# Gated linear attention layer, then hybrid attention layer with routed experts

A Trainium2 kernel in Tile, and a series of changes to it. Each change is traced through the code, then its result is given.

The kernel runs a gated linear attention layer with a convolutional FFN, then a second layer that mixes attention, a delta-rule branch and 32 routed experts taken in 16 pairs. Dense products go through `linA_` and `linB_`, generators that stream weight tiles in, split them into high and low parts and issue three matmuls per block with `mm3`; `linA_` accumulates in the four banks of `pm`, while short-lived results rotate through the four banks of `ps`. In the expert loop each pair runs `gate_up`, `gather` and `down`, and `combine` adds every pair's output into the four `yps` banks, which stay open to the end. Tile tracks reads and writes of tiles and sets the semaphores, while `tc.issue_after` adds ordering edges on one engine. Slots of one tag are granted in the order in which the code first writes the tiles.

## The inputs

The reference program's inputs, by name, type and shape:

~~~text
x: float32 [1, 256, 1024]
l0_norm1: float32 [1024]
l0_gla_w_in: float32 [1024, 3088]
l0_gla_w_alpha_up: float32 [16, 512]
l0_gla_b_alpha: float32 [512]
l0_gla_out_norm: float32 [1024]
l0_gla_w_out: float32 [1024, 1024]
l0_norm2: float32 [1024]
l0_ffn_w_up: float32 [1024, 5632]
l0_ffn_conv_w: float32 [3, 5632]
l0_ffn_conv_b: float32 [5632]
l0_ffn_w_down: float32 [2816, 1024]
l1_norm1: float32 [1024]
l1_rwkv_mu: float32 [6, 1024]
l1_rwkv_w_rkv: float32 [3, 1024, 1024]
l1_rwkv_w0: float32 [1024]
l1_rwkv_w1: float32 [1024, 64]
l1_rwkv_w2: float32 [64, 1024]
l1_rwkv_a0: float32 [1024]
l1_rwkv_a1: float32 [1024, 64]
l1_rwkv_a2: float32 [64, 1024]
l1_rwkv_g1: float32 [1024, 128]
l1_rwkv_g2: float32 [128, 1024]
l1_rwkv_k_k: float32 [1024]
l1_rwkv_k_a: float32 [1024]
l1_rwkv_r_k: float32 [1024]
l1_rwkv_gn_g: float32 [1024]
l1_rwkv_gn_b: float32 [1024]
l1_rwkv_w_out: float32 [1024, 1024]
l1_norm2: float32 [1024]
l1_ffn_w_up: float32 [1024, 5632]
l1_ffn_conv_w: float32 [3, 5632]
l1_ffn_conv_b: float32 [5632]
l1_ffn_w_down: float32 [2816, 1024]
l2_norm1: float32 [1024]
l2_sb_w_qkv: float32 [1024, 3072]
l2_sb_w_out: float32 [1024, 1024]
l2_norm2: float32 [1024]
l2_ffn_w_up: float32 [1024, 5632]
l2_ffn_conv_w: float32 [3, 5632]
l2_ffn_conv_b: float32 [5632]
l2_ffn_w_down: float32 [2816, 1024]
l3_norm1: float32 [1024]
l3_ml_w_in: float32 [1024, 3080]
l3_ml_b_if: float32 [8]
l3_ml_out_norm: float32 [1024]
l3_ml_w_out: float32 [1024, 1024]
l3_norm2: float32 [1024]
l3_ffn_w_up: float32 [1024, 5632]
l3_ffn_conv_w: float32 [3, 5632]
l3_ffn_conv_b: float32 [5632]
l3_ffn_w_down: float32 [2816, 1024]
final_norm: float32 [1024]
c_2: float32 [1, 1024]
w_ada_2: float32 [1, 1024, 6144]
b_ada_2: float32 [1, 6144]
w_in_2: float32 [1, 1024, 8024]
kv_norm_g_2: float32 [1, 256]
w_uk_2: float32 [1, 8, 256, 128]
w_uv_2: float32 [1, 8, 256, 128]
conv_w_2: float32 [1, 4, 3072]
a_log_2: float32 [1, 8]
dt_bias_2: float32 [1, 8]
dn_norm_g_2: float32 [1, 128]
w_br_att_2: float32 [1, 1024, 1024]
w_br_dn_2: float32 [1, 1024, 1024]
w_out_2: float32 [1, 1024, 1024]
w_route_grp_2: float32 [1, 1024, 4]
w_route_exp_2: float32 [1, 1024, 32]
w_gate_2: float32 [1, 32, 1024, 512]
w_up_2: float32 [1, 32, 1024, 512]
w_down_2: float32 [1, 32, 512, 1024]
ln_g_2: float32 [1, 2, 1024]
ln_b_2: float32 [1, 2, 1024]
~~~

## The kernel

This version passes the check below. Parts that the changes do not touch are left out, as marked.

~~~python
import itertools
from contextlib import ExitStack
import numpy as np
import concourse.bass as bass
import concourse.tile as tile
from concourse import mybir
F32 = mybir.dt.float32
F32R = mybir.dt.float32r
I32 = mybir.dt.int32
AF = mybir.ActivationFunctionType
ALU = mybir.AluOpType
AX = mybir.AxisListType.X
PSUM = bass.MemoryType.PSUM
DRAM = bass.MemoryType.DRAM
T, D = 256, 1024
FF = 2816
NE = 32
CAP = 64
NRAW, NHI, NLO = 6, 4, 4
N_WO, N_UP, DN_ADA = 5, 4, range(18)
BIG = 1e30
ALPHA = float(2.0 ** 0.25)
ATT_SCALE = 128.0 ** -0.5
IDX_SCALE = (8.0 ** -0.5) * (64.0 ** -0.5)
C_COLS = {}
# ... lines 26 to 56 left out
CONST = constants()
N_KEEP = C_COLS["u16"][0]
V_SIZES = [("gcw", 66), ("ucw", 66), ("gcb", 22), ("ucb", 22), ("cvw", 96), ("c", 8), ("bada", 48), ("fn", 8), ("lg", 8),
           ("lb", 8)]
V_COLS = {}
# ... lines 62 to 65 left out
V_N = _o
R_NAMES = ["norm1", "out_norm", "norm2", "ln_g1", "ln_b1"]
R_N = len(R_NAMES) * 1024
S_SIZES = [("kvg", 256), ("dng", 128), ("alog", 8), ("dtb", 8)]
S_COLS = {}
# ... lines 71 to 74 left out
S_N = _o
def build(tc, I, out, dbg=None):
    nc = tc.nc
    with ExitStack() as ctx:
        _build(ctx, tc, nc, I, out, dbg or {})
def _build(ctx, tc, nc, I, out, dbg):
    pe, act, dve, pool = nc.tensor, nc.scalar, nc.vector, nc.gpsimd
    keep = ctx.enter_context(tc.tile_pool(name="keep", bufs=1))
    wp = ctx.enter_context(tc.tile_pool(name="wp", bufs=3))
    resp = ctx.enter_context(tc.tile_pool(name="resp", bufs=2))
    xsp = ctx.enter_context(tc.tile_pool(name="xsp", bufs=1))
    smp = ctx.enter_context(tc.tile_pool(name="smp", bufs=4))
    pm = ctx.enter_context(tc.tile_pool(name="pm", bufs=4, space=PSUM))
    ps = ctx.enter_context(tc.tile_pool(name="ps", bufs=4, space=PSUM))
    dp = ctx.enter_context(tc.tile_pool(name="dp", bufs=1, space=DRAM))
    def tap(name, ap):
        if name in dbg:
            nc.sync.dma_start(out=dbg[name], in_=ap)
    def bank(pool_=None, name="bank"):
        p = ps if pool_ is None else pool_
        return p.tile([128, 512], F32, tag="b", name=name)
    xres = resp.tile([128, 2, 1024], F32, tag="res", name="xres")
    cst = keep.tile([128, N_KEEP], F32, name="cst")
    rstk = ExitStack()
    rp = rstk.enter_context(tc.tile_pool(name="early", bufs=1, side="right", reuse_waits="tile"))
    cst2 = rp.tile([128, CONST.shape[1] - N_KEEP], F32, name="cst2")
    junks = ExitStack()
    junkp = junks.enter_context(tc.tile_pool(name="junkp", bufs=2, side="right", reuse_waits="tile"))
    adas = ExitStack()
    adap = adas.enter_context(tc.tile_pool(name="ada", bufs=1))
    gla = ExitStack()
    gp = gla.enter_context(tc.tile_pool(reuse_waits="tile", name="gla", bufs=1))
    def g4(shape, name):
        return gp.tile([128] + list(shape), F32, tag="g4", name=name, bufs=8)
# ... lines 109 to 115 left out
    mhalf = keep.tile([128, 32], F32, name="mhalf")
    pool.memset(mhalf, -0.5)
    vec = rp.tile([128, V_N], F32, name="vec")
    svec = rp.tile([128, S_N], F32, name="svec")
    def C(n):
        o, s = C_COLS[n]
        return cst[:, o:o + s] if o < N_KEEP else cst2[:, o - N_KEEP:o - N_KEEP + s]
    def V(n):
        o, s = V_COLS[n]
        return vec[:, o:o + s]
    def SV(n):
        o, s = S_COLS[n]
        return svec[:, o:o + s]
    ident = C("ident")
    def row(n, pl, eng=None, **kw):
        r = pl.tile([128, 1024], F32, name="row_" + n, **kw)
        i = R_NAMES.index(n)
        (eng or pool).dma_start(out=r, in_=I["rows"][i * 1024:(i + 1) * 1024].partition_broadcast(128))
        return r
    lo_last, hi_last, raw_last = [None], [None], [None]
    pins = []
    def wload(src, kn, cn):
        raw = wp.tile([128, kn, cn], F32, tag="raw", name="raw", bufs=NRAW)
        raw_last[0] = nc.sync.dma_start(out=raw, in_=src).ins
        lo = wp.tile([128, kn, cn], F32R, tag="lo", name="wlo", bufs=NLO)
        hi = wp.tile([128, kn, cn], F32R, tag="hi", name="whi", bufs=NHI)
# ... lines 142 to 147 left out
        return hi, lo
    def kslice(w, k0, kn, c0, cn):
        return w[k0 * 128:(k0 + kn) * 128, c0:c0 + cn].rearrange("(k p) n -> p k n", p=128)
    mm_last = [None]
    def mm3(o, ah, al, bh, bl, start, stop, **kw):
        pe.matmul(o, lhsT=ah, rhs=bh, start=start, stop=False, **kw)
        pe.matmul(o, lhsT=ah, rhs=bl, start=False, stop=False, **kw)
        mm_last[0] = pe.matmul(o, lhsT=al, rhs=bh, start=False, stop=stop, **kw).ins
    def linB_(xs, w, c0, ncols, sink):
        xh, xl = xs
        for ct in range(-(-ncols // 256)):
# ... lines 159 to 169 left out
    def linA_(xs, w, K, c0, sink, head=1, tail=1, fine=1):
        xh, xl = xs
        KT = K // 128
        for ct in range(2):
            p = [bank(pm) for _ in range(2)]
            def part(tb, k0, kn, hi, lo, cs=slice(0, 512)):
                ts = slice(tb * 128, (tb + 1) * 128)
                for k in range(kn):
                    kk = k0 + k
                    mm3(p[tb][:, cs], xh[:, kk, ts], xl[:, kk, ts], hi[:, k, cs], lo[:, k, cs], kk == 0, kk == KT - 1, skip_group_check=fine > 1)
            held = []
            tiles = [(k0, 2) for k0 in range(0, KT, 2)]
            for i, (k0, kn) in enumerate(tiles):
                held.append((k0, kn) + wload(kslice(w, k0, kn, c0 + ct * 512, 512), kn, 512))
                last = i == len(tiles) - 1
                if not last and (i < head - 1 and ct == 0 or i >= len(tiles) - tail and ct == 1):
                    yield
                    continue
                n = fine if last and ct == 1 else 1
                for tb in range(2):
                    for c in range(n):
                        cs = slice(c * 512 // n, (c + 1) * 512 // n)
                        for t in held:
                            part(tb, *t, cs)
                        if last and fine == 1:
                            sink(ct, tb, p[tb])
                        elif last:
                            sink(ct * 512 + cs.start, tb, p[tb][:, cs])
                held = []
                yield
    def turns(*gens):
        gens = list(gens)
        while gens:
            for g in list(gens):
                try:
                    next(g)
                    yield
                except StopIteration:
                    gens.remove(g)
    def run(*gens):
        for _ in turns(*gens):
            pass
    def linA(*a, **k):
        run(linA_(*a, **k))
    def linB(*a, **k):
        run(linB_(*a, **k))
    def xtile(slot, dt=F32, name="xt", shape=(8, 256)):
        return xsp.tile([128] + list(shape), dt, tag=f"x{slot}", name=name)
    def split_pair(h, l):
        return xtile(h, F32R, "xh"), xtile(l, F32R, "xl")
    def tsplit_block(src, tb, xs, scale=1.0, kqs=(0, 1)):
        xh, xl = xs
        for kq in kqs:
            p = bank()
            pv = p.rearrange("p (k t) -> p k t", k=4)
            for k in range(4):
                kk = kq * 4 + k
                pe.transpose(pv[:, k], src[:, kk * 128:(kk + 1) * 128], ident)
            oh = xh[:, kq * 4:kq * 4 + 4, tb * 128:(tb + 1) * 128]
            ol = xl[:, kq * 4:kq * 4 + 4, tb * 128:(tb + 1) * 128]
            ia = act.activation(out=oh, in_=pv, func=AF.Copy, scale=scale)
            iv = dve.scalar_tensor_tensor(out=ol, in0=pv, scalar=scale, in1=oh.bitcast(F32), op0=ALU.mult,
                                          op1=ALU.subtract)
        return ia.ins, iv.ins
    pow_last = [None]
    def rsqrt(ms, eps, n):
        a = smp.tile([128, n], F32, tag="rs_a", name="rs_a")
        r = smp.tile([128, n], F32, tag="rs_r", name="rs_r")
        dve.tensor_scalar(out=a, in0=ms, scalar1=eps, scalar2=None, op0=ALU.add)
        pool.tensor_tensor(out=r, in0=a, in1=mhalf[:, :n], op=ALU.pow)
        return r
    def junk():
        return junkp.tile([128, 516], F32, tag="junk", name="junk")
    def rms_stat(src, n, scale):
        if n <= 512:
            ms = smp.tile([128, 1], F32, tag="ms", name="ms")
            act.activation(out=junk()[:, :n], in_=src, func=AF.Square, scale=scale, accum_out=ms)
            return rsqrt(ms, 1e-6, 1)
        m2 = smp.tile([128, 2], F32, tag="ms2", name="ms2")
        for i in range(2):
            half_stat(m2, i, src[:, i * 512:(i + 1) * 512])
        return half_rms(m2)
    def half_stat(m2, i, src):
        act.activation(out=junk()[:, :512], in_=src, func=AF.Square, scale=1 / 32.0, accum_out=m2[:, i:i + 1])
    def half_rms(m2):
        a = smp.tile([128, 1], F32, tag="rs_a1", name="rs_a1")
        r = smp.tile([128, 1], F32, tag="rs_r1", name="rs_r1")
        dve.scalar_tensor_tensor(out=a, in0=m2[:, 0:1], scalar=1e-6, in1=m2[:, 1:2], op0=ALU.add, op1=ALU.add)
        pow_last[0] = pool.tensor_tensor(out=r, in0=a, in1=mhalf[:, :1], op=ALU.pow).ins
        return r
    xs1 = split_pair(0, 1)
    def norm_split(src, g, tmp, tb, xs, r):
        for c in range(2):
            cs = slice(c * 512, (c + 1) * 512)
            dve.scalar_tensor_tensor(out=tmp[:, cs], in0=src[:, cs], scalar=r, in1=g[c], op0=ALU.mult, op1=ALU.mult)
        return tsplit_block(tmp, tb, xs)
    n1h = n1[:, 0:512], n1[:, 512:1024]
    va = gp.tile([128, 2, 1024], F32, name="va")
    def sink_v(ct, tb, p):
        act.activation(out=va[:, tb, ct * 512:(ct + 1) * 512], in_=p, func=AF.Copy)
    gv = linA_(xs1, I["l0_gla_w_in"], 1024, 1024, sink_v, head=2)
    r1 = rms_stat(xres[:, 0], 1024, 1 / 32.0), rms_stat(xres[:, 1], 1024, 1 / 32.0)
    for tb in range(2):
        ia, iv = norm_split(xres[:, tb], n1h, g4([1024], "xn"), tb, xs1, r1[tb])
        next(gv)
    with tc.issue_after(pow_last[0]):
        pool.dma_start(out=vec, in_=I["vec"])
        pool.dma_start(out=cst[:, 128:], in_=I["cst"][:, 128:N_KEEP])
        pool.dma_start(out=cst2, in_=I["cst"][:, N_KEEP:])
        pool.dma_start(out=svec, in_=I["svec"].partition_broadcast(128))
    condT = adap.tile([128, 8], F32, name="condT")
    ada_acc = {}
    modT = adap.tile([128, 6, 8], F32, name="modT")
    def ada(m, kk):
        raw = wp.tile([128, 1024], F32, tag="raw", name="raw_a", bufs=NRAW)
        nc.sync.dma_start(out=raw, in_=I["w_ada_2"][0][kk * 128:(kk + 1) * 128, m * 1024:(m + 1) * 1024])
        if kk == 0:
            ada_acc[m] = adap.tile([128, 1024], F32, tag="ada", name="ada_acc")
        acc = ada_acc[m]
        with tc.issue_after(lo_last[0]):
            cs = condT[:, kk:kk + 1]
            if kk == 0:
# ... lines 292 to 310 left out
    def adas_():
        while ada_todo:
            ada(*ada_todo.pop(0))
            yield
    ada_gen = adas_()
    def ada_with(g):
        for _ in g:
            next(ada_gen, None)
            yield
    rowscr = dp.tile([9, 1024], F32, name="rowscr")
    ro = adap.tile([128, 9, 8], F32, name="ro")
    gbt = keep.tile([128, 2, 8], F32, name="gbt")
    sh1_, sc1_, gt1_, sh2_, sc2_, gt2_ = (modT[:, m] for m in range(6))
    def rows_out(n0, n):
        p = bank()
        pe.transpose(p[0:n * 8, 0:128], ro[:, n0:n0 + n].rearrange("p n j -> p (n j)"), ident)
        oT = adap.tile([n * 8, 128], F32, name=f"oT{n0}")
        dve.tensor_copy(out=oT, in_=p[0:n * 8, 0:128])
        pool.dma_start(out=rowscr[n0:n0 + n].rearrange("n (j c) -> (n j) c", j=8), in_=oT)
    def rows_a():
        dve.scalar_tensor_tensor(out=ro[:, 0], in0=sc1_, scalar=1.0, in1=V("fn"), op0=ALU.add, op1=ALU.mult)
        dve.tensor_scalar(out=ro[:, 1], in0=V("fn"), scalar1=ALPHA, scalar2=None, op0=ALU.mult)
        dve.tensor_copy(out=ro[:, 2], in_=sh1_)
        rows_out(0, 3)
# ... lines 335 to 344 left out
    def spread(src, n, ct, p=None):
        more, p = p is not None, bank() if p is None else p
        for j in range(4):
            r = n * 8 + ct * 4 + j
            pe.matmul(p[:, j * 128:(j + 1) * 128], lhsT=ident[0:src.shape[0], r:r + 1].to_broadcast([src.shape[0], 128]), rhs=src,
                      start=not more or j == 0, stop=not more, skip_group_check=more)
        return p
    def spread_to(out, src, n):
        for ct in range(2):
            act.activation(out=out[:, ct * 512:(ct + 1) * 512], in_=spread(src, n, ct), func=AF.Copy)
        return out
    def scrow(src, name, pl, **kw):
        r = pl.tile([128, 1024], F32, name=name, **kw)
        pool.dma_start(out=r, in_=src.partition_broadcast(128))
        return r
    with gla:
        w = I["l0_gla_w_in"]
        wup = gp.tile([17, 512], F32, name="wup")
        with tc.issue_after(pow_last[0]):
            pool.dma_start(out=wup, in_=I["wup"])
            onorm = row("out_norm", gp)
        al = gp.tile([32, 256], F32, name="al")
# ... lines 367 to 369 left out
        def sink_q(ct, p):
            act.activation(out=qT[:, ct * 2:ct * 2 + 2], in_=p, func=AF.Copy, scale=128.0 ** -0.5)
        def sink_k(ct, p):
            hs = slice(ct * 2, ct * 2 + 2)
            act.activation(out=kT[:, hs], in_=p, func=AF.Copy)
            for t in (en, ed):
                dve.tensor_tensor(out=t[:, hs], in0=t[:, hs], in1=kT[:, hs], op=ALU.mult)
        def sink_r(ct, tb, p):
            s = slice(ct * 512, (ct + 1) * 512)
            g = gp.tile([128, 512], F32, tag="gr", name="gr", bufs=2)
            act.activation(out=g, in_=p, func=AF.Silu)
            dve.tensor_tensor(out=og[tb][:, s], in0=og[tb][:, s], in1=g, op=ALU.mult)
            if ct == 0:
                tsplit_block(og[tb], tb, xs2, kqs=(0,))
        run(gv)
        with tc.issue_after(hi_last[0]):
            act.activation(out=condT, in_=V("c"), func=AF.Silu)
        linB(xs1, I["wal"], 0, 128, lambda ct, p: dve.tensor_copy(out=al[0:16], in_=p[0:16, 0]))
# ... lines 388 to 390 left out
        for tb in range(2):
            pe.matmul(pl[tb], lhsT=al[0:17, tb * 128:(tb + 1) * 128], rhs=wup, start=True, stop=True)
            act.activation(out=a[:, tb], in_=pl[tb], func=AF.Abs)
        act.activation(out=a, in_=a, func=AF.Exp, scale=-1.0)
        act.activation(out=a, in_=a, func=AF.Ln, bias=1.0)
        for tb in range(2):
            dve.scalar_tensor_tensor(out=la[:, tb], in0=pl[tb], scalar=0.0, in1=a[:, tb], op0=ALU.min, op1=ALU.subtract)
        run(ada_with(linB_(xs1, w, 0, 512, sink_q)))
        cum = g4([4, 256], "cum")
        for hp in range(2):
# ... lines 401 to 411 left out
        act.activation(out=eb, in_=cum, func=AF.Exp)
        act.activation(out=en, in_=cum, func=AF.Exp, scale=-1.0)
        cumc = cum.rearrange("p h (c t) -> p (h c) t", c=4)
        dve.tensor_tensor(out=ed.rearrange("p h (c t) -> p (h c) t", c=4),
# ... lines 416 to 418 left out
        dve.tensor_tensor(out=qd, in0=qT, in1=eb, op=ALU.mult)
        run(ada_with(linB_(xs1, w, 512, 512, sink_k)))
        ki, ke = en, ed
        xs2 = split_pair(2, 3)
        gr = ada_with(linA_(xs1, w, 1024, 2048, sink_r))
        for _ in range(GR):
            next(gr)
        after = mm_last[0]
        scT = g4([2, 4, 128], "scT")
        ket = g4([2, 4, 128], "ket")
        for tb in range(2):
            ts = slice(tb * 128, (tb + 1) * 128)
            p = bank()
            pv = p.rearrange("p (h t) -> p h t", h=4)
            for h in range(4):
                with tc.issue_after(after):
                    pe.matmul(pv[:, h], lhsT=ki[:, h, ts], rhs=qd[:, h, ts], start=True, stop=True)
            dve.tensor_tensor(out=scT[:, tb], in0=pv, in1=C("u")[:, None, :].to_broadcast([128, 4, 128]), op=ALU.mult)
            p = bank()
            pv = p.rearrange("p (h t) -> p h t", h=4)
            for h in range(4):
                with tc.issue_after(after):
                    pe.transpose(pv[:, h], ke[:, h, ts], ident)
            act.activation(out=ket[:, tb], in_=pv, func=AF.Copy)
        for _ in range(GR2):
            next(gr)
        after = mm_last[0]
        S = [None] * 4
        og = []
        for tb in range(2):
            og.append(g4([1024], "og"))
            for h in range(4):
                vs = slice(h * 256, (h + 1) * 256)
                o = bank()[:, 0:256]
                with tc.issue_after(after):
                    pe.matmul(o, lhsT=scT[:, tb, h], rhs=va[:, tb, vs], start=True, stop=False, skip_group_check=True)
                for half in range(2):
                    n = tb * 2 + half
                    rs = slice(half * 64, half * 64 + 64)
                    if n > 0:
                        pe.matmul(o[rs], lhsT=qd[:, h, n * 64:(n + 1) * 64], rhs=S[h], start=False, stop=True,
                                  skip_group_check=True)
                    if n < 3:
                        sp = bank()[:, 0:256]
                        pe.matmul(sp, lhsT=ket[rs, tb, h], rhs=va[rs, tb, vs], start=True, stop=True)
                        sn = gp.tile([128, 256], F32, tag=f"S{h}", name=f"S{h}", bufs=2)
                        if n == 0:
# ... lines 466 to 470 left out
                r = rms_stat(o, 256, 1 / 16.0)
                dve.scalar_tensor_tensor(out=og[tb][:, vs], in0=o, scalar=r, in1=onorm[:, vs], op0=ALU.mult, op1=ALU.mult)
        run(gr)
        for tb in range(2):
            tsplit_block(og[tb], tb, xs2, kqs=(1,))
    x1 = resp.tile([128, 2, 1024], F32, tag="res", name="x1")
    def sink_res(xin, xout, m2, more=None):
        def f(ct, tb, p):
            s = slice(ct * 512, (ct + 1) * 512)
            dve.tensor_tensor(out=xout[:, tb, s], in0=p, in1=xin[:, tb, s], op=ALU.add)
            half_stat(m2[tb], ct, xout[:, tb, s])
            if more:
                more(tb, s)
        return f
    def ms2s():
        return [smp.tile([128, 2], F32, tag="ms2", name="ms2") for _ in range(2)]
    m2x1 = ms2s()
    scr = [[dp.tile([8 * 16512], F32, name=f"scr{i}{hg}") for hg in range(2)] for i in range(2)]
    xs3 = split_pair(0, 1)
    hst = ExitStack()
    hp_ = hst.enter_context(tc.tile_pool(reuse_waits="tile", name="hrow", bufs=1))
    with tc.tile_pool(reuse_waits="tile", name="ffn", bufs=2) as fp:
        n2 = row("norm2", fp, bufs=1)
        xn2 = [fp.tile([128, 1024], F32, tag="xn", name="xn2") for _ in range(2)]
        def gained(tb, s):
            if s.start == 0:
                dve.tensor_tensor(out=xn2[tb][:, s], in0=x1[:, tb, s], in1=n2[:, s], op=ALU.mult)
        go = linA_(xs2, I["l0_gla_w_out"], 1024, 0, sink_res(xres, x1, m2x1, gained), tail=TA)
        run(ada_with(itertools.islice(go, N_WO)))
        run(go)
        tap("x1", x1)
        r2 = [half_rms(m2x1[tb]) for tb in range(2)]
        c0, c1 = slice(0, 512), slice(512, 1024)
        for tb in range(2):
            xn = xn2[tb]
            act.activation(out=xn[:, c0], in_=xn[:, c0], func=AF.Identity, scale=r2[tb])
            dve.scalar_tensor_tensor(out=xn[:, c1], in0=x1[:, tb, c1], scalar=r2[tb], in1=n2[:, c1], op0=ALU.mult, op1=ALU.mult)
            ia, iv = tsplit_block(xn, tb, xs3)
        pins += [(), ()] + [(ia, iv)] * FP_
        zt = junk()
        with tc.issue_after(pow_last[0]):
            pool.memset(zt, 0.0)
            for hg in range(2):
                for i in range(2):
                    pool.dma_start(out=scr[1][hg].rearrange("(i p x) -> i p x", i=2, p=128)[i], in_=zt)
        hh = fp.tile([128, 22, 256], F32R, name="hh", bufs=1)
        hl = fp.tile([128, 22, 256], F32R, name="hl", bufs=1)
        w = I["l0_ffn_w_up"]
        with tc.issue_after(iv):
            rows_a()
        sc1 = scrow(rowscr[0], "sc1", hp_)
        x2r = scrow(rowscr[1], "x2r", hp_)
        sh1 = scrow(rowscr[2], "sh1", hp_)
        def conv(p, c, ch, cw, cb, o):
            wv = V(cw).rearrange("p (j c) -> p j c", j=3)
            act.activation(out=o, in_=p[:, c], func=AF.Identity, scale=wv[:, 2, ch:ch + 1], bias=V(cb)[:, ch:ch + 1])
            dve.scalar_tensor_tensor(out=o[:, 1:], in0=p[:, c, :255], scalar=wv[:, 1, ch:ch + 1], in1=o[:, 1:],
                                     op0=ALU.mult, op1=ALU.add)
            dve.scalar_tensor_tensor(out=o[:, 2:], in0=p[:, c, :254], scalar=wv[:, 0, ch:ch + 1], in1=o[:, 2:],
                                     op0=ALU.mult, op1=ALU.add)
        for i in range(11):
            gu = {}
            def sink(nm, cw, cb):
                def f(ct, p):
                    o = fp.tile([128, 2, 256], F32, tag=nm, name=nm)
                    for c in range(2):
                        conv(p, c, i * 2 + c, cw, cb, o[:, c])
                    gu[nm] = o
                return f
            linB(xs3, w, i * 256, 256, sink("g", "gcw", "gcb"))
            linB(xs3, w, FF + i * 256, 256, sink("u", "ucw", "ucb"))
            if i % 4 < N_UP:
                next(ada_gen, None)
            g, u = gu["g"], gu["u"]
            act.activation(out=g, in_=g, func=AF.Silu)
# ... lines 546 to 548 left out
        xp = resp.tile([128, 2, 1024], F32, tag="res", name="xp")
        h1 = [fp.tile([128, 1024], F32, tag="xn", name=f"h1{i}") for i in range(2)]
        m2xp = ms2s()
        def scaled(tb, s):
            dve.tensor_tensor(out=h1[tb][:, s], in0=xp[:, tb, s], in1=sc1[:, s], op=ALU.mult)
        gd = linA_((hh, hl), I["l0_ffn_w_down"], FF, 0, sink_res(x1, xp, m2xp, scaled), tail=TB)
        for i in range(22):
            next(gd)
            if i in DN_ADA:
                next(ada_gen, None)
        if len(ada_todo):
            print("LEFT", len(ada_todo))
        run(ada_gen)
        with tc.issue_after(lo_last[0]):
            rows_b()
        run(gd)
        xsh = split_pair(2, 3)
        w = I["w_in_2"][0]
        rx = [half_rms(m2xp[tb]) for tb in range(2)]
        for tb in range(2):
            h = h1[tb]
            for c in range(2):
                s = slice(c * 512, (c + 1) * 512)
                dve.scalar_tensor_tensor(out=h[:, s], in0=h[:, s], scalar=rx[tb], in1=sh1[:, s], op0=ALU.mult, op1=ALU.add)
            ia, iv = tsplit_block(h, tb, xsh)
        pins += [()] * ZH + [(ia, iv)] * ZP_
    tap("xp", xp)
    h4 = lambda p: p.rearrange("p (h t) -> p h t", h=4)
    def sink_z(ct, tb, p):
        zv = ytok[tb].rearrange("p (h t) -> p h t", h=8)[:, ct * 4:ct * 4 + 4]
        act.activation(out=zv, in_=h4(p), func=AF.Silu)
        pool.tensor_tensor(out=zv, in0=zv, in1=SV("dng")[:, None, :].to_broadcast([128, 4, 128]), op=ALU.mult)
    gz = linA_(xsh, w, 1024, 4952, sink_z, head=ZH)
    for _ in range(ZH):
        next(gz)
    x2 = xp
    with tc.issue_after(lo_last[0]):
        for tb in range(2):
            dve.scalar_tensor_tensor(out=x2[:, tb], in0=xp[:, tb], scalar=rx[tb], in1=x2r, op0=ALU.mult, op1=ALU.mult)
# ... lines 588 to 591 left out
    dst = dstk.enter_context(tc.tile_pool(reuse_waits="tile", name="second", bufs=1))
    dnk = ExitStack()
    dnp = dnk.enter_context(tc.tile_pool(reuse_waits="tile", name="dn", bufs=1))
    sbc = ExitStack()
    sb = sbc.enter_context(tc.tile_pool(reuse_waits="tile", name="idx", bufs=1))
    def q4(shape=(128, 4, 256), name="q4", bufs=1):
        return sb.tile(list(shape), F32, tag=name, name=name, bufs=bufs)
    cqk = [dst.tile([128, 8, 256], F32, tag="cq", name="cqk0")]
    ytok = [dnp.tile([128, 1024], F32, name=f"ytok{i}") for i in range(2)]
    bc4 = lambda ap: ap[:, :, None].to_broadcast([128, 4, 128])
    mg = resp.tile([128, 2, 1024], F32, tag="res", name="mg")
    g1_ = dst.tile([128, 2, 1024], F32, name="g1_")
    def sink_g(t):
        def f(ct, tb, p):
            act.activation(out=t[:, tb, ct * 512:(ct + 1) * 512], in_=p, func=AF.Tanh, scale=0.5)
        return f
    def sink_b(t, fin):
        def f(ct, tb, p):
            g = t[:, tb, ct * 512:(ct + 1) * 512]
            dve.scalar_tensor_tensor(out=g, in0=g, scalar=1.0, in1=p, op0=ALU.add, op1=ALU.mult)
            if fin:
                dve.tensor_tensor(out=g, in0=g, in1=g1_[:, tb, ct * 512:(ct + 1) * 512], op=ALU.add)
        return f
    kidx = sb.tile([128, 256], F32, name="kidx")
    smT = sb.tile([128, 256], F32, name="smT")
    def sink_sm(ct, p):
        act.activation(out=kidx[0:64], in_=p[0:64, 0], func=AF.Copy)
        act.activation(out=smT[64:96], in_=p[64:96, 0], func=AF.Copy)
    linB(xsh, I["wsm"], 0, 128, sink_sm)
    pool.dma_start(out=kidx[64:128], in_=kidx[0:64])
    smt = sb.tile([128, 2, 24], F32, name="smt")
# ... lines 623 to 639 left out
    kvh = dst.tile([128, 2, 256], F32R, name="kvh")
    kvl = dst.tile([128, 2, 256], F32R, name="kvl")
# ... lines 642 to 650 left out
    wi = sb.tile([128, 2, 8], F32, name="wi")
    dve.tensor_scalar(out=wi, in0=smt[:, :, 0:8], scalar1=IDX_SCALE, scalar2=None, op0=ALU.mult)
    mb = []
    for tb in range(2):
        Sk = 128 * (tb + 1)
        acc = sb.tile([128, 256], F32, tag="iacc", name="iacc", bufs=2)
        for h in range(8):
# ... lines 658 to 660 left out
            rl = sb.tile([128, 256], F32, tag="rl", name="rl", bufs=3)
# ... lines 662 to 668 left out
        v0 = sb.tile([128, 256], F32, tag="tkv", name="tkv", bufs=2)
        v1 = sb.tile([128, 256], F32, tag="tkv", name="tkw", bufs=2)
# ... lines 671 to 674 left out
        for it in range(8):
            m8 = sb.tile([128, 8], F32, tag="m8", name="m8", bufs=2)
            dve.max(out=m8, in_=v0[:, :Sk])
            dve.match_replace(out=v0[:, :Sk], in_to_replace=m8, in_values=v0[:, :Sk], imm_value=-3e38)
        m = dst.tile([128, 256], F32, tag="mb", name="mb", bufs=2)
# ... lines 680 to 684 left out
    def dn_conv(hg, *others):
        cv = {"q": cqk[hg][:, 0:4], "k": cqk[hg][:, 4:8], "v": cvs[:, hg * 4:hg * 4 + 4]}
        ssq = smp.tile([128, 2, 2, 4], F32, tag="ssq", name="ssq", bufs=2)
# ... lines 688 to 714 left out
        def allc():
            for g in convs:
                yield from g
        return cv, ssq, turns(allc(), *others)
    def s16(name, n=8):
        return dst.tile([128, 2, n], F32, name=name)
    b8 = lambda ap: ap[:, None, :].to_broadcast([128, 2, 8])
    av, bv = smt[:, :, 8:16], smt[:, :, 16:24]
    za = sb.tile([128, 2, 8], F32, name="za")
    zb = sb.tile([128, 2, 8], F32, name="zb")
# ... lines 725 to 730 left out
    ea = sb.tile([128, 8], F32, name="ea")
# ... lines 732 to 738 left out
    GG = s16("GG", 16)
# ... lines 740 to 745 left out
    G, GL = GG[:, :, 0:8], GG[:, :, 8:16]
# ... lines 747 to 751 left out
    wr = sb.tile([128, 8, 36], F32, name="wr")
    pool.dma_start(out=wr, in_=I["wr"].rearrange("(k p) n -> p k n", p=128))
    wgb = [keep.tile([128, 8, 36], F32, name="wg"), sb.tile([128, 8, 36], F32, name="wb")]
    wgs = sb.tile([128, 2, 36], F32, name="wgs")
    wst = keep.tile([128, 2, 36], F32, name="wst")
# ... lines 757 to 766 left out
    sb = sbc.enter_context(tc.tile_pool(reuse_waits="tile", name="dnb", bufs=1))
    def dtile(shape, name, bufs=1):
        return sb.tile([128] + list(shape), F32, tag=name, name=name, bufs=bufs)
    def turned(src):
        p = bank()
        for h in range(4):
            pe.transpose(h4(p)[:, h], src[:, h:h + 1].to_broadcast([128, 128]), ident)
        return p
    def dn_prep_a(hg, cv, ssq):
# ... lines 776 to 778 left out
        rqk = smp.tile([128, 2, 2, 4], F32, tag="rqk", name="rqk", bufs=2)
# ... lines 780 to 784 left out
        bk = smp.tile([128, 2, 4], F32, tag="bk", name="bk", bufs=2)
        kg = smp.tile([128, 2, 4], F32, tag="kg", name="kg", bufs=2)
        kt_ = smp.tile([128, 2, 4], F32, tag="kt", name="kt", bufs=2)
# ... lines 788 to 790 left out
        AT = dtile((2, 4, 128), "AT")
        qkT = dst.tile([128, 2, 4, 128], F32, tag="qkT", name="qkT", bufs=2)
        gl = smp.tile([128, 2, 4, 2], F32, tag="gl", name="gl", bufs=2)
# ... lines 794 to 824 left out
        W = dtile((512,), "am", 2)[0:64, 0:256].rearrange("p (a b) -> p a b", a=16)
# ... lines 826 to 834 left out
    def dn_prep_b(hg, d, others, n):
# ... lines 836 to 838 left out
        TT = dtile((2, 4, 128), "TT")
# ... lines 840 to 862 left out
        for l in (4, 5):
# ... lines 864 to 868 left out
            for tb in range(2):
                am = dtile((4, 128), "am", 2)
                pool.tensor_tensor(out=am, in0=AT[:, tb], in1=C(f"m{l}")[:, None, :].to_broadcast([128, 4, 128]), op=ALU.mult)
                X = dtile((4, 128), "X", 2)
# ... lines 873 to 878 left out
            for tb in range(2):
                X = Xs[tb]
# ... lines 881 to 895 left out
    def dn_chunks(hg, d):
# ... lines 897 to 899 left out
        for n in range(4):
# ... lines 901 to 921 left out
            def inter(start):
                for h in range(4):
                    pe.matmul(pov[rs, h], lhsT=qd[:, h, n * 64:(n + 1) * 64], rhs=St[:, h], start=start and h == 0, stop=False, skip_group_check=True)
# ... lines 925 to 933 left out
            if half == 1:
# ... lines 935 to 938 left out
                ms = smp.tile([128, 4], F32, tag="ms4", name="ms4", bufs=2)
                dve.tensor_reduce(out=ms, in_=jv, op=ALU.add, axis=AX)
                dve.tensor_scalar(out=ms, in0=ms, scalar1=1 / 128.0, scalar2=1e-6, op0=ALU.mult, op1=ALU.add)
                rr = smp.tile([128, 4], F32, tag="rr4", name="rr4", bufs=2)
# ... lines 943 to 952 left out
    qa = dst.tile([128, 8, 256], F32, tag="cq", name="qa")
    def sink_qa(ct, p):
        act.activation(out=qa[:, ct * 2:ct * 2 + 2], in_=p, func=AF.Copy)
    kth, vat = [], []
    def kv_():
        wuk, wuv = (I[n][0].rearrange("h (k p) d -> p (h k) d", p=128) for n in ("w_uk_2", "w_uv_2"))
        for hp in range(4):
            if hp % 2 == 0:
                hi, lo = wload(wuk[:, hp * 4:hp * 4 + 8], 8, 128)
                kth.append(dst.tile([128, 4, 256], F32, tag="qkT", name="kth", bufs=2))
# ... lines 963 to 973 left out
        for ct in range(2):
# ... lines 975 to 977 left out
            for tb in range(2):
# ... lines 979 to 984 left out
                yield
    def more():
        yield from linA_(xsh, w, 1024, 7000, sink_g(g1_))
        yield from linB_(xsh, w, 0, 1024, sink_qa)
        yield from kv_()
# ... lines 990 to 1001 left out
    pre = ctx.enter_context(tc.tile_pool(reuse_waits="tile", name="pre", bufs=1, side="right"))
    rowsT = pre.tile([48, 128], F32, name="rowsT")
    pool.dma_start(out=rowsT, in_=rowscr[3:9].rearrange("n (j c) -> (n j) c", j=8))
    sbc = ExitStack()
    sb = sbc.enter_context(tc.tile_pool(reuse_waits="tile", name="att", bufs=1))
# ... lines 1007 to 1043 left out
    def load(d, s):
        with tc.issue_after(piece_last[0]) if piece_last[0] else ExitStack():
            piece_last[0] = nc.sync.dma_start(out=d, in_=s).ins
    def wpiece(n=1):
        for _ in range(n):
# ... lines 1049 to 1054 left out
            if len(slot) == 2:
                for e, (pl, tg, bf) in enumerate(slot):
                    pl = mp if pl == "pf" else pl
                    t = pl.tile([128, 1024], F32, tag=tg, name="wmoe", bufs=bf)
# ... lines 1059 to 1061 left out
            else:
                pl, tg, bf = slot
                pl = mp if pl == "pf" else pl
                t = pl.tile([128, 2, 1024], F32, tag=tg, name="wmoe", bufs=bf)
# ... lines 1066 to 1075 left out
    yatt = xtile(1, F32R, "yatth"), sb.tile([128, 8, 256], F32R, name="yattl")
    def att_p(tb, hp):
# ... lines 1078 to 1087 left out
        mx = smp.tile([128, 2], F32, tag="mx", name="mx")
        dve.tensor_reduce(out=mx, in_=s, op=ALU.max, axis=AX)
        dve.tensor_scalar(out=mx, in0=mx, scalar1=-1.0, scalar2=None, op0=ALU.mult)
        sums = smp.tile([128, 2], F32, tag="sums", name="sums")
# ... lines 1092 to 1136 left out
    mp = ctx2.enter_context(tc.tile_pool(reuse_waits="tile", name="moe", bufs=2))
# ... lines 1138 to 1140 left out
    gt1 = spread_to(mp.tile([128, 1024], F32, name="gt1", tag="xg", bufs=1), rowsT, 0)
    gbi = mp.tile([128, 2, 4, 2], F32, name="gbi", bufs=1)
    for n in range(2):
        pool.dma_start(out=gbi[:, n], in_=rowscr[5 + n].rearrange("(q p k) -> p q k", q=4, k=2))
    def mt(shape, name):
        return mp.tile([128] + list(shape), F32, name=name, bufs=1)
    lst = [smp.tile([128, 4, 6], F32, tag="bnst", name="bnst") for _ in range(2)]
    v3 = resp.tile([128, 2, 1024], F32, tag="res", name="v3")
    v3T = mp.tile([128, 8, 256], F32, tag="pf", name="v3T", bufs=NPF)
    plg = [bank() for _ in range(2)]
    late = []
    def sink_o(c, tb, p):
# ... lines 1153 to 1161 left out
        for q in range(c, c + n, 256):
            dve.bn_stats(out=lst[tb][:, q // 256], in_=v3[:, tb, q:q + 256])
        def more():
            p = bank()
            pv = p.rearrange("p (k t) -> p k t", k=4)
# ... lines 1167 to 1180 left out
    def lstat(st):
        mvv = smp.tile([128, 2], F32, tag="bnmv", name="bnmv")
        dve.bn_aggr(out=mvv, in_=st)
        return mvv[:, 0:1], rsqrt(mvv[:, 1:2], 1e-5, 1)
# ... lines 1185 to 1193 left out
    def route(tb):
        m, r = lstat(lst[tb])
        nm = smp.tile([128, 1], F32, tag="nm", name="nm")
# ... lines 1197 to 1221 left out
    def onehots(pr, tb):
        return dve.tensor_tensor(out=dms[pr][:, tb], in0=pos[:, tb, 2 * pr:2 * pr + 2, None].to_broadcast([128, 2, 64]),
                                 in1=C("io64")[:, None, :].to_broadcast([128, 2, 64]), op=ALU.is_equal).ins
    def pick(p, pr, f4, tb):
        for f in range(4):
            ff = f4 * 4 + f
            pe.matmul(p[:, f * 128:(f + 1) * 128], lhsT=n3[:, tb, (ff // 2) * 256 + ff % 2:(ff // 2) * 256 + 256:2], rhs=dms[pr][:, tb].rearrange("p e c -> p (e c)"),
                      start=tb == 0 and f == 0, stop=tb == 1, skip_group_check=True)
    dms = {0: mp.tile([128, 2, 2, 64], F32, tag="dm", name="dm", bufs=1)}
# ... lines 1231 to 1259 left out
    def gather(pr):
        if pr:
            dms[pr] = mp.tile([128, 2, 2, 64], F32, tag="dm", name="dm", bufs=1)
            for tb in range(2):
                onehots(pr, tb)
        dm = dms[pr]
        xg = mp.tile([128, 8, 128], F32, tag="xg", name="xg", bufs=1)
        for f4 in range(2):
            p = picked[f4] if pr == 0 else bank()
            pv = p.rearrange("p (k t) -> p k t", k=4)
            for tb in range(2 if pr else 0):
                pick(p, pr, f4, tb)
            for f in range(4):
                ff = f4 * 4 + f
                act.activation(out=xg[:, ff], in_=pv[:, f], func=AF.Identity, scale=gbi[:, 0, ff // 2, ff % 2:ff % 2 + 1],
                               bias=gbi[:, 1, ff // 2, ff % 2:ff % 2 + 1])
        if pr == 0:
            with tc.issue_after(idm):
                gates()
        dg = dm
        for tb in range(2):
            dve.tensor_tensor(out=dg[:, tb], in0=dm[:, tb], in1=Gm[:, tb, 2 * pr:2 * pr + 2, None].to_broadcast([128, 2, 64]), op=ALU.mult)
        p = bank()
        pv = p[:, 0:256].rearrange("p (k t) -> p k t", k=2)
        for tb in range(2):
            pe.transpose(pv[:, tb], dg[:, tb].rearrange("p e c -> p (e c)"), ident)
        cT = few[0][:, 1 + pr % 3].rearrange("p (t c) -> p t c", t=2) if pr % 3 else mp.tile([128, 2, 128], F32, tag="cT", name="cT", bufs=1)
        act.activation(out=cT, in_=pv, func=AF.Copy)
        return xg, cT
    NP = NE // 2
# ... lines 1290 to 1297 left out
    novi = mp.tile([1, 1], I32, name="novi", bufs=1)
    dve.tensor_copy(out=novi, in_=p[0:1, 0:1])
    dve.tensor_tensor(out=gov, in0=gov, in1=Gm, op=ALU.mult)
    normT = mp.tile([16, 128], F32, name="normT", bufs=1)
    pool.dma_start(out=normT, in_=I["rows"][3072:5120].rearrange("(q c) -> q c", q=16))
    def overflow():
        def wdyn(nm, kk, rows, shape, e):
            t = mp.tile([128] + shape, F32, tag="xg", name="wdyn", bufs=1)
            pool.dma_start(out=t, in_=I[nm][0, bass.ds(e, 1), kk * rows:(kk + 1) * rows, :].rearrange("o (k p) n -> p (o k) n", p=128))
            return t
        nover = nc.values_load(novi[0:1, 0:1], min_val=0, max_val=1024)
        with tc.If(nover > 0):
            with tc.For_i(0, NE, 1) as e:
                for tb in range(2):
# ... lines 1312 to 1338 left out
                    for ct, cs in enumerate(halves):
                        a = hst_[0][:, 0]
                        dve.scalar_tensor_tensor(out=a, in0=py[ct], scalar=gov[:, tb, bass.ds(e, 1)], in1=gt2[:, cs], op0=ALU.mult, op1=ALU.mult)
                        pe.matmul(yps[tb][ct], lhsT=ident, rhs=a, start=False, stop=False, skip_group_check=True)
    fst = [smp.tile([128, 4, 6], F32, tag="bnst", name="bnst") for _ in range(2)]
    hst_ = []
    def early(name):
        return mp.tile([128, 1024], F32, tag="early", name=name, bufs=3)
    few, fewn = [], [0]
    def ye_tile():
        fewn[0] += 1
        return few[0][:, fewn[0] % 2]
    def gate_up(pr, xg):
        gps = {}
        for nm in ("w_gate_2", "w_up_2"):
            p = bank()
            for k in range(8):
                for e in range(2):
                    es = slice(e * 64, e * 64 + 64)
                    pe.matmul(p[es], lhsT=xg[:, k, es], rhs=wt[pr, nm, k // 2, e][:, (k % 2) * 512:(k % 2) * 512 + 512], start=k == 0, stop=k == 7)
            gps[nm] = p
        if pr == 0:
            hst_.append(early("hsT").rearrange("p (a n) -> p a n", a=2))
            few.append(early("few").rearrange("p (a n) -> p a n", a=4))
        hs_ = hst_[0][:, 0]
        act.activation(out=hs_, in_=gps["w_gate_2"], func=AF.Silu)
        dve.tensor_tensor(out=hs_, in0=hs_, in1=gps["w_up_2"], op=ALU.mult)
        return hs_
    def turn(hs_, last=False):
        p = bank()
        pv = p.rearrange("p (k t) -> p k t", k=4)
        for k in range(4):
            pe.transpose(pv[:, k], hs_[:, k * 128:(k + 1) * 128], ident)
        hT = mp.tile([128, 4, 128], F32, tag="xg", name="hT", bufs=1) if last else h4(hst_[0][:, 1])
        act.activation(out=hT, in_=pv, func=AF.Copy)
        return hT
    def down(pr, hT, cT):
        last = pr == NP - 1
        def combine(c, ye):
            for tb in range(2):
                yq = yps[tb][c // 2][:, c % 2 * 256:c % 2 * 256 + 256]
                pe.matmul(yq, lhsT=cT[:, tb], rhs=ye, start=False, stop=last, skip_group_check=True)
                if last:
                    dve.bn_stats(out=fst[tb][:, c], in_=yq)
        ye = None
        for c in range(4):
            yp = bank()
            for k in range(4):
                for e in range(2):
                    es = slice(e * 64, e * 64 + 64)
                    i = pe.matmul(yp[es, 0:256], lhsT=hT[:, k, es], rhs=wt[pr, "w_down_2", c, e][:, k * 256:(k + 1) * 256], start=k == 0, stop=k == 3)
            if ye is not None:
                with tc.issue_after(i.ins):
                    combine(c - 1, ye)
            ye = ye_tile()
# ... lines 1394 to 1396 left out
    for pr in range(NP):
        last = pr == NP - 1
        while cnt[0] < ahead[pr]:
            wpiece()
        hs_, cT_ = gate_up(pr, xg), cT
        if last:
            lgb = xtile(ends[0], name="lgb", shape=(2, 1024))
            for n in range(2):
                spread_to(lgb[:, n], normT, n)
        if not last and pr != MID:
            xg, cT = gather(pr + 1)
        if pr == 1:
            yps = [[bank(pm) for _ in range(2)] for _ in range(2)]
            for ct in range(2):
                for tb in range(2):
                    spread(rowsT, 5, ct, yps[tb][ct])
            gt2 = spread_to(early("gt2"), rowsT, 1)
        if pr == RES:
            for ct in range(2):
                pa = spread(rowsT, 4, ct)
                for tb in range(2):
                    for q in range(0, 512, 256):
                        ax = ye_tile()
                        dve.tensor_tensor(out=ax, in0=n3[:, tb, ct * 512 + q:ct * 512 + q + 256], in1=pa[:, q:q + 256], op=ALU.mult)
                        pe.matmul(yps[tb][ct][:, q:q + 256], lhsT=ident, rhs=ax, start=False, stop=False, skip_group_check=True)
        nxt = turn(hs_, True) if last else None
        if todo is not None:
            down(*todo)
        todo = pr, nxt if last else turn(hs_), cT_
        if pr == MID or last:
            down(*todo)
            todo = None
        if pr == MID:
            overflow()
            xg, cT = gather(pr + 1)
    mrs = [lstat(fst[tb]) for tb in range(2)]
    fin = xtile(ends[1], name="fin", shape=(2, 1024))
    for tb in range(2):
        v = fin[:, tb]
        for ct, cs in enumerate(halves):
            dve.scalar_tensor_tensor(out=v[:, cs], in0=yps[tb][ct], scalar=mrs[tb][0], in1=lgb[:, 0, cs], op0=ALU.subtract, op1=ALU.mult)
            dve.scalar_tensor_tensor(out=v[:, cs], in0=v[:, cs], scalar=mrs[tb][1], in1=lgb[:, 1, cs], op0=ALU.mult, op1=ALU.add)
            nc.sync.dma_start(out=out[0, tb * 128:(tb + 1) * 128, cs], in_=v[:, cs])
NPE, NPF, MID, N1 = 6, 3, 7, 18
GR, GR2 = 0, 3
RES = 4
FIRST, EP = 11, 2
RA, RB = 5, 2
TA, TB = 1, 2
BA, AHD = (0, 2), 3
# ... lines 1447 to 1449 left out
    def fm(a, n):
        return a.reshape(-1, n, 128).transpose(2, 0, 1).reshape(128, -1)
# ... lines 1452 to 1470 left out
DIRECT = ["x", "l0_gla_w_in", "l0_gla_w_out", "l0_ffn_w_up", "l0_ffn_w_down", "w_ada_2", "w_in_2", "w_uk_2",
          "w_uv_2", "w_br_att_2", "w_br_dn_2", "w_out_2", "w_gate_2", "w_up_2", "w_down_2"]
def kernel(**inputs):
    import concourse.bacc as _bacc
    from concourse.bass_utils import run_bass_kernel_spmd as _run
    nc = _bacc.Bacc("TRN2", target_bir_lowering=False, num_devices=1)
    arrays, I = {}, {}
    for n, a in pack(inputs).items():
        arrays[f"in_{n}_dram"] = a
        I[n] = nc.dram_tensor(f"in_{n}_dram", a.shape, mybir.dt.from_np(a.dtype), kind="ExternalInput").ap()
    out = nc.dram_tensor("out_0_dram", (1, T, D), F32, kind="ExternalOutput").ap()
    with tile.TileContext(nc) as tc:
        build(tc, I, out)
    r = _run(nc, [arrays], core_ids=[0])
    return r.results[0]["out_0_dram"]
~~~

## The check

Each version is built for the chip and then run in the instruction-level simulator with its race detector on. The run must end, and the outputs must be finite and agree with the reference within bounds. A version can fail by a data race (a PSUM bank conflict among them), a semaphore race, a deadlock, NaN or inf, wrong values, a read of memory that it has not written, or a refusal by the build. The simulator fills memory that was never written with NaN and refuses most reads of bytes that still belong to an earlier tile. Tile gives a tile its slot at its first write; tiles of one tag take their slots in the order in which the code first writes them, while other ready work may be reordered; a deadlock over slots is found when the kernel is built.

## Change 1, to the kernel above

~~~diff
--- before.py
+++ after.py
@@ -347,7 +347,7 @@
         for j in range(4):
             r = n * 8 + ct * 4 + j
             pe.matmul(p[:, j * 128:(j + 1) * 128], lhsT=ident[0:src.shape[0], r:r + 1].to_broadcast([src.shape[0], 128]), rhs=src,
-                      start=not more or j == 0, stop=not more, skip_group_check=more)
+                      start=not more, stop=not more, skip_group_check=more)
         return p
     def spread_to(out, src, n):
         for ct in range(2):
@@ -440,18 +440,16 @@
                 with tc.issue_after(after):
                     pe.transpose(pv[:, h], ke[:, h, ts], ident)
             act.activation(out=ket[:, tb], in_=pv, func=AF.Copy)
-        for _ in range(GR2):
-            next(gr)
-        after = mm_last[0]
         S = [None] * 4
+        msq = [smp.tile([128, 4], F32, tag="gms", name="gms", bufs=2) for _ in range(2)]
         og = []
         for tb in range(2):
             og.append(g4([1024], "og"))
             for h in range(4):
                 vs = slice(h * 256, (h + 1) * 256)
                 o = bank()[:, 0:256]
-                with tc.issue_after(after):
-                    pe.matmul(o, lhsT=scT[:, tb, h], rhs=va[:, tb, vs], start=True, stop=False, skip_group_check=True)
+                first = tb == 0
+                pe.matmul(o, lhsT=scT[:, tb, h], rhs=va[:, tb, vs], start=True, stop=False, skip_group_check=True)
                 for half in range(2):
                     n = tb * 2 + half
                     rs = slice(half * 64, half * 64 + 64)
@@ -485,27 +483,20 @@
     def ms2s():
         return [smp.tile([128, 2], F32, tag="ms2", name="ms2") for _ in range(2)]
     m2x1 = ms2s()
+    go = linA_(xs2, I["l0_gla_w_out"], 1024, 0, sink_res(xres, x1, m2x1), tail=TA)
+    run(ada_with(itertools.islice(go, N_WO)))
+    run(go)
+    tap("x1", x1)
     scr = [[dp.tile([8 * 16512], F32, name=f"scr{i}{hg}") for hg in range(2)] for i in range(2)]
     xs3 = split_pair(0, 1)
     hst = ExitStack()
     hp_ = hst.enter_context(tc.tile_pool(reuse_waits="tile", name="hrow", bufs=1))
     with tc.tile_pool(reuse_waits="tile", name="ffn", bufs=2) as fp:
         n2 = row("norm2", fp, bufs=1)
-        xn2 = [fp.tile([128, 1024], F32, tag="xn", name="xn2") for _ in range(2)]
-        def gained(tb, s):
-            if s.start == 0:
-                dve.tensor_tensor(out=xn2[tb][:, s], in0=x1[:, tb, s], in1=n2[:, s], op=ALU.mult)
-        go = linA_(xs2, I["l0_gla_w_out"], 1024, 0, sink_res(xres, x1, m2x1, gained), tail=TA)
-        run(ada_with(itertools.islice(go, N_WO)))
-        run(go)
-        tap("x1", x1)
         r2 = [half_rms(m2x1[tb]) for tb in range(2)]
-        c0, c1 = slice(0, 512), slice(512, 1024)
-        for tb in range(2):
-            xn = xn2[tb]
-            act.activation(out=xn[:, c0], in_=xn[:, c0], func=AF.Identity, scale=r2[tb])
-            dve.scalar_tensor_tensor(out=xn[:, c1], in0=x1[:, tb, c1], scalar=r2[tb], in1=n2[:, c1], op0=ALU.mult, op1=ALU.mult)
-            ia, iv = tsplit_block(xn, tb, xs3)
+        n2h = n2[:, 0:512], n2[:, 512:1024]
+        for tb in range(2):
+            ia, iv = norm_split(x1[:, tb], n2h, fp.tile([128, 1024], F32, tag="xn", name="xn2"), tb, xs3, r2[tb])
         pins += [(), ()] + [(ia, iv)] * FP_
         zt = junk()
         with tc.issue_after(pow_last[0]):
@@ -1438,7 +1429,7 @@
             dve.scalar_tensor_tensor(out=v[:, cs], in0=v[:, cs], scalar=mrs[tb][1], in1=lgb[:, 1, cs], op0=ALU.mult, op1=ALU.add)
             nc.sync.dma_start(out=out[0, tb * 128:(tb + 1) * 128, cs], in_=v[:, cs])
 NPE, NPF, MID, N1 = 6, 3, 7, 18
-GR, GR2 = 0, 3
+GR = 2
 RES = 4
 FIRST, EP = 11, 2
 RA, RB = 5, 2
~~~

The change drops the `start` flag on `spread`'s matmuls into a passed-in bank, sets `GR` to 2 without the `GR2` steps, removes the ordering edge of the opening `o` matmuls, and moves `go` ahead of the `ffn` pool with `norm_split` after it. Two things are to be checked: whether the first matmul into each `yps` bank overwrites what earlier `pm` tiles left, and whether `sink_r` runs only after `og` is written.

`yps = [[bank(pm) for _ in range(2)] for _ in range(2)]` takes all four slots of `pm`, which earlier held accumulators such as those of `linA_`. The first writes are the four calls `spread(rowsT, 5, ct, yps[tb][ct])`. With `p` given, `more` is True, so `start=not more` is False on all sixteen matmuls; `combine` and the `RES` block also pass `start=False`. The Trainium skill's PSUM page says that written-bits stay set until a flagged matmul clears them, and that an unflagged one adds where a bit is set. `mm3` groups end in unflagged matmuls, which set bits. The calls cover all 512 columns of each bank, so they meet set bits and read what an earlier `pm` tile left. The simulator refuses that read; a chip would add the stale sums.

`linA_` takes four steps per `ct` and calls its sink on the fourth. `GR = 2` stops before that, and `run(gr)` stands behind the loop that fills `og`, so this place holds. The version breaks at the first write into `yps`.

Verdict: it reads memory that it has not written, or goes out of bounds.

Result: the version read memory that it had not written, or went out of bounds.

~~~text
RuntimeError: Attempt to read data for psum tensor bank_7632 (id: 307) accessed memory that's potentially conflicting with
  - bank_7086 (line 95, 
~~~

## Change 2, to the kernel above

~~~diff
--- before.py
+++ after.py
@@ -450,8 +450,7 @@
             for h in range(4):
                 vs = slice(h * 256, (h + 1) * 256)
                 o = bank()[:, 0:256]
-                with tc.issue_after(after):
-                    pe.matmul(o, lhsT=scT[:, tb, h], rhs=va[:, tb, vs], start=True, stop=False, skip_group_check=True)
+                pe.matmul(o, lhsT=scT[:, tb, h], rhs=va[:, tb, vs], start=True, stop=False, skip_group_check=True)
                 for half in range(2):
                     n = tb * 2 + half
                     rs = slice(half * 64, half * 64 + 64)
~~~

The change takes the opening matmul of each `o` out of `tc.issue_after(after)`, leaving its operands and flags alone. Two things are to be checked: whether the tracked dependencies on `scT`, `va` and the bank alone put that matmul after its inputs and before the `o[rs]` accumulations, and whether the `ps` banks behind `o` and `sp` can still be handed out without a cycle of waits.

The opening matmul reads `scT[:, tb, h]`, written by `dve.tensor_tensor(out=scT[:, tb], ...)` in the loop before, and `va[:, tb, vs]`, written by `sink_v`. Tile tracks both accesses, so the matmul waits for them without the edge. `after` named the last matmul of three `gr` steps, which writes a `pm` bank and supplies no operand here. `start=True` clears the bits of the bank and writes 128 partitions by 256 columns. The `o[rs]` matmuls write some of the same bytes, so tracking keeps them behind, and with `start=False` they add.

Per head, `o` takes one `ps` bank and `sp` takes two at `tb` 0 (`n` 0 and 1) or one at `tb` 1 (`n` 2): three at most, of four. `linA_` reaches its sink on step four, so the three `gr` steps ask for no `ps` bank through `sink_r`. The diff alters no tile, reader or code order; banks are requested in the same sequence with one PE edge fewer per head, and a removed edge adds no wait. No circle can form.

Verdict: it passes the check.

Result: the version passed the check.

## Change 3, on top of change 2

~~~diff
--- before.py
+++ after.py
@@ -440,16 +440,15 @@
                 with tc.issue_after(after):
                     pe.transpose(pv[:, h], ke[:, h, ts], ident)
             act.activation(out=ket[:, tb], in_=pv, func=AF.Copy)
-        for _ in range(GR2):
-            next(gr)
-        after = mm_last[0]
         S = [None] * 4
+        msq = [smp.tile([128, 4], F32, tag="gms", name="gms", bufs=2) for _ in range(2)]
         og = []
         for tb in range(2):
             og.append(g4([1024], "og"))
             for h in range(4):
                 vs = slice(h * 256, (h + 1) * 256)
                 o = bank()[:, 0:256]
+                first = tb == 0
                 pe.matmul(o, lhsT=scT[:, tb, h], rhs=va[:, tb, vs], start=True, stop=False, skip_group_check=True)
                 for half in range(2):
                     n = tb * 2 + half
@@ -484,27 +483,20 @@
     def ms2s():
         return [smp.tile([128, 2], F32, tag="ms2", name="ms2") for _ in range(2)]
     m2x1 = ms2s()
+    go = linA_(xs2, I["l0_gla_w_out"], 1024, 0, sink_res(xres, x1, m2x1), tail=TA)
+    run(ada_with(itertools.islice(go, N_WO)))
+    run(go)
+    tap("x1", x1)
     scr = [[dp.tile([8 * 16512], F32, name=f"scr{i}{hg}") for hg in range(2)] for i in range(2)]
     xs3 = split_pair(0, 1)
     hst = ExitStack()
     hp_ = hst.enter_context(tc.tile_pool(reuse_waits="tile", name="hrow", bufs=1))
     with tc.tile_pool(reuse_waits="tile", name="ffn", bufs=2) as fp:
         n2 = row("norm2", fp, bufs=1)
-        xn2 = [fp.tile([128, 1024], F32, tag="xn", name="xn2") for _ in range(2)]
-        def gained(tb, s):
-            if s.start == 0:
-                dve.tensor_tensor(out=xn2[tb][:, s], in0=x1[:, tb, s], in1=n2[:, s], op=ALU.mult)
-        go = linA_(xs2, I["l0_gla_w_out"], 1024, 0, sink_res(xres, x1, m2x1, gained), tail=TA)
-        run(ada_with(itertools.islice(go, N_WO)))
-        run(go)
-        tap("x1", x1)
         r2 = [half_rms(m2x1[tb]) for tb in range(2)]
-        c0, c1 = slice(0, 512), slice(512, 1024)
-        for tb in range(2):
-            xn = xn2[tb]
-            act.activation(out=xn[:, c0], in_=xn[:, c0], func=AF.Identity, scale=r2[tb])
-            dve.scalar_tensor_tensor(out=xn[:, c1], in0=x1[:, tb, c1], scalar=r2[tb], in1=n2[:, c1], op0=ALU.mult, op1=ALU.mult)
-            ia, iv = tsplit_block(xn, tb, xs3)
+        n2h = n2[:, 0:512], n2[:, 512:1024]
+        for tb in range(2):
+            ia, iv = norm_split(x1[:, tb], n2h, fp.tile([128, 1024], F32, tag="xn", name="xn2"), tb, xs3, r2[tb])
         pins += [(), ()] + [(ia, iv)] * FP_
         zt = junk()
         with tc.issue_after(pow_last[0]):
@@ -1437,7 +1429,7 @@
             dve.scalar_tensor_tensor(out=v[:, cs], in0=v[:, cs], scalar=mrs[tb][1], in1=lgb[:, 1, cs], op0=ALU.mult, op1=ALU.add)
             nc.sync.dma_start(out=out[0, tb * 128:(tb + 1) * 128, cs], in_=v[:, cs])
 NPE, NPF, MID, N1 = 6, 3, 7, 18
-GR, GR2 = 0, 3
+GR = 2
 RES = 4
 FIRST, EP = 11, 2
 RA, RB = 5, 2
~~~

The change advances `gr` two steps before the score matmuls instead of three after them, adds unused `msq` and `first`, runs `go` before the `ffn` pool opens, and forms `xn2` through `norm_split`. Two things are to be checked: whether `gr`'s weight tiles and banks get slots without a cycle and `sink_r` follows `og`'s writes, and whether `norm_split` reads complete `x1`, `n2` and `r2`.

`linA_` has eight k blocks here, so four tiles per `ct`, and with `head` and `tail` at 1 it empties `held` in every step. The two steps under `GR = 2` each load one weight tile, beside what `ada_gen` loads (`NRAW`, `NHI`, `NLO` are 6, 4, 4), and their matmuls read `xs1` and weights into two `pm` banks. They need nothing coded later, so the score matmuls behind `after` wait on work coded before them. The sink is called on steps four and eight, both inside `run(gr)`, after the loop has written every `vs` slice of both `og` tiles. `msq` is never written and takes no slot.

`go` also has eight steps: five through `islice(go, N_WO)`, three through `run(go)`. Its sinks write both halves of `x1` and both columns of each `m2x1`, with `more` left at None, so no `ffn` tile is touched. `n2` is filled over 1024 columns by `row`, and `r2` reads both columns. `norm_split` is coded after all three, so Tile orders its reads behind them; it writes both halves of `tmp` before `tsplit_block`, and the two tiles have two `xn` slots.

Verdict: it passes the check.

Result: the version passed the check.

## Change 4, on top of change 3

~~~diff
--- before.py
+++ after.py
@@ -347,7 +347,7 @@
         for j in range(4):
             r = n * 8 + ct * 4 + j
             pe.matmul(p[:, j * 128:(j + 1) * 128], lhsT=ident[0:src.shape[0], r:r + 1].to_broadcast([src.shape[0], 128]), rhs=src,
-                      start=not more or j == 0, stop=not more, skip_group_check=more)
+                      start=not more, stop=not more, skip_group_check=more)
         return p
     def spread_to(out, src, n):
         for ct in range(2):
@@ -441,14 +441,12 @@
                     pe.transpose(pv[:, h], ke[:, h, ts], ident)
             act.activation(out=ket[:, tb], in_=pv, func=AF.Copy)
         S = [None] * 4
-        msq = [smp.tile([128, 4], F32, tag="gms", name="gms", bufs=2) for _ in range(2)]
         og = []
         for tb in range(2):
             og.append(g4([1024], "og"))
             for h in range(4):
                 vs = slice(h * 256, (h + 1) * 256)
                 o = bank()[:, 0:256]
-                first = tb == 0
                 pe.matmul(o, lhsT=scT[:, tb, h], rhs=va[:, tb, vs], start=True, stop=False, skip_group_check=True)
                 for half in range(2):
                     n = tb * 2 + half
~~~

The change makes `spread` pass `start=False` on every matmul into a bank given by its caller, and deletes the assignments of `msq` and `first`. Two things are to be checked: whether the first matmuls into the `yps` banks overwrite rather than add to what earlier `pm` tiles left there, and whether no remaining line of the `og` loop reads `msq` or `first`.

At `pr == 1` the four `yps` tiles take the four slots of `pm`, used before by accumulators such as `p = [bank(pm) for _ in range(2)]` in `linA_`. Their first writers are the sixteen matmuls of `spread(rowsT, 5, ct, yps[tb][ct])`. There `more` is True, so `start=not more` is False for every `j`; the `j == 0` matmul used to clear the whole bank's bits so that `j` 1 to 3 overwrote too. By the Trainium skill's PSUM page the bits belong to physical PSUM, stay set until a flagged matmul clears them, and make an unflagged matmul add. The `mm3` groups end in unflagged matmuls that leave bits set. The spread therefore reads and adds bytes that still belong to an earlier `pm` tile. The simulator refuses the read, and a chip would carry stale sums into the output.

`msq` and `first` were assigned in the version it starts from, while the kernel above passes without those assignments and holds every remaining line of the loop. Deleting them leaves no reader behind, so only the `yps` banks break.

Verdict: it reads memory that it has not written, or goes out of bounds.

Result: the version read memory that it had not written, or went out of bounds.

~~~text
RuntimeError: Attempt to read data for psum tensor bank_7630 (id: 307) accessed memory that's potentially conflicting with
  - bank_7084 (line 95, 
~~~

## Change 5, to the kernel above

~~~diff
--- before.py
+++ after.py
@@ -347,7 +347,7 @@
         for j in range(4):
             r = n * 8 + ct * 4 + j
             pe.matmul(p[:, j * 128:(j + 1) * 128], lhsT=ident[0:src.shape[0], r:r + 1].to_broadcast([src.shape[0], 128]), rhs=src,
-                      start=not more or j == 0, stop=not more, skip_group_check=more)
+                      start=not more, stop=not more, skip_group_check=more)
         return p
     def spread_to(out, src, n):
         for ct in range(2):
@@ -440,10 +440,8 @@
                 with tc.issue_after(after):
                     pe.transpose(pv[:, h], ke[:, h, ts], ident)
             act.activation(out=ket[:, tb], in_=pv, func=AF.Copy)
-        for _ in range(GR2):
-            next(gr)
-        after = mm_last[0]
         S = [None] * 4
+        msq = [smp.tile([128, 4], F32, tag="gms", name="gms", bufs=2) for _ in range(2)]
         og = []
         for tb in range(2):
             og.append(g4([1024], "og"))
~~~

The change makes `spread` pass `start=False` on every matmul into a caller's bank, removes the `GR2` steps of `gr` with the reassignment of `after`, and allocates `msq`. Two things are to be checked: whether the first matmul into each `yps` bank finds its written-bits clear, and whether `gr`, left wholly to `run(gr)`, and the earlier `after` keep the `o` and `og` order valid.

Four `bank(pm)` tiles form `yps`, and `pm` has `bufs=4`, so each sits where an earlier accumulator stood. The first instructions to write them are the matmuls in `spread(rowsT, 5, ct, yps[tb][ct])`, four per bank. `more` is True there and `start=not more` gives False, so none clears the bank. The later matmuls in `combine` and at `RES` are unflagged as well. Earlier `mm3` groups set written-bits on the columns they wrote, and the Trainium skill's PSUM page has them stay set until a flagged matmul clears them. The four matmuls cover all 512 columns, find set bits and read the old contents as a partial sum. Those bytes belong to an earlier tile, so the simulator refuses the read; a chip would add them.

With `GR = 0`, `after` stays the last `mm3` matmul before any step of `gr`, coded ahead of every `o`, so the edge points backwards. All eight `gr` steps fall in `run(gr)`, behind the loop that writes `og`, and `msq` is never written. That order holds; the version fails at the first `yps` write.

Verdict: it reads memory that it has not written, or goes out of bounds.

Result: the version read memory that it had not written, or went out of bounds.

~~~text
RuntimeError: Attempt to read data for psum tensor bank_7634 (id: 307) accessed memory that's potentially conflicting with
  - bank_7088 (line 95, 
~~~
